# A change to a kernel

A Trainium2 kernel in Tile for eight cores. Each change is traced through the code before it is run; then its result is given, and at the end why.

## The inputs

From the reference program:

~~~python
D_MODEL = 1024
BATCH = 1
SEQ = 512
DEPTH = 2
HEAD_DIM = 64
N_EVEN = (DEPTH + 1) // 2
N_ODD = DEPTH // 2
NORM_EPS = 1e-6
D_FF = ((8 * D_MODEL // 3 + 255) // 256) * 256
POOL_WINDOWS = (2, 4, 8, 16)
POOL_GROUPS = len(POOL_WINDOWS)
POOL_WIDTH = D_MODEL // 4
POOL_GC = POOL_WIDTH // POOL_GROUPS
ATTN_Q_HEADS = (3 * D_MODEL // 4) // HEAD_DIM
ATTN_KV_HEADS = ATTN_Q_HEADS // 3
GQA_GROUP = ATTN_Q_HEADS // ATTN_KV_HEADS
WINDOW = 128
ATTN_BLOCK = 128
ROPE_THETA = 10000.0
EVEN_IN = POOL_WIDTH + (ATTN_Q_HEADS + 2 * ATTN_KV_HEADS) * HEAD_DIM
EVEN_MIX = POOL_WIDTH + ATTN_Q_HEADS * HEAD_DIM
CONV_CH = D_MODEL // 2
CONV_K = 31
SSM_INNER = D_MODEL
SSM_HEAD_DIM = 64
SSM_HEADS = SSM_INNER // SSM_HEAD_DIM
SSM_GROUPS = 4
SSM_STATE = 128
SSM_CONV = 4
SSM_CHUNK = 128
SSM_XBC = SSM_INNER + 2 * SSM_GROUPS * SSM_STATE
ODD_IN = 2 * CONV_CH + SSM_INNER + SSM_XBC + 2 * SSM_HEADS
ODD_MIX = CONV_CH + SSM_INNER
~~~

## The kernel

This version passes the check below. Parts that the changes do not touch are left out, as marked.

~~~python
import numpy as np
import concourse.bass as bass
from concourse import mybir
BF = mybir.dt.bfloat16
F32 = mybir.dt.float32
I32 = mybir.dt.int32
AF = mybir.ActivationFunctionType
OP = mybir.AluOpType
AX = mybir.AxisListType
GROUPS = [list(range(8))]
P = 128
D = 1024
EPS = 1e-6
# ... lines 14 to 35 left out
def _tables():
# ... lines 37 to 39 left out
    cos = np.tile(np.cos(ang).T, (4, 1)).astype(np.float32)
    sin = np.tile(np.sin(ang).T, (4, 1)).astype(np.float32)
    t["kcs"] = np.stack([cos, sin], 1)
    q = np.zeros((2, P, 2, 2, P), np.float32)
    mask = np.zeros((2, P, 2, 384), np.float32)
    for par in range(2):
        for b in range(2):
            tok = _own_tokens(b, par)
            q[par, :, b, 0] = cos[:, tok] * 0.125
            q[par, :, b, 1] = sin[:, tok] * 0.125
            keys = 128 * b + np.arange(384)
            mask[par, :, b] = np.where(np.abs(tok[:, None] - keys[None]) <= 128, 0.0, NEG)
    t["qcs"] = q
    t["mask"] = mask
    rot = np.zeros((P, P), np.float32)
    for base in (0, 64):
        for i in range(32):
            rot[base + 32 + i, base + i] = -1.0
            rot[base + i, base + 32 + i] = 1.0
    t["rot"] = rot
    pm = np.zeros((4, 2, P, 2, 3, P), np.float32)
    for g, w in enumerate((2, 4, 8, 16)):
# ... lines 62 to 66 left out
        for par in range(2):
            for b in range(2):
                cols = full[128 * b:128 * b + 384][:, _own_tokens(b, par)]
                pm[g, par, :, b] = cols.reshape(3, P, P).transpose(1, 0, 2)
    t["pm"] = pm
    k = np.arange(P)
    tri = np.stack([(k[:, None] <= k[None]), (k[:, None] >= k[None])], 1).astype(np.float32)
    t["tri"] = tri
    t["trineg"] = np.where(tri > 0, 0.0, NEG).astype(np.float32)
    t["ident2"] = np.tile(np.eye(64, dtype=np.float32), (2, 1))
    t["ident"] = np.eye(P, dtype=np.float32)
# ... lines 78 to 84 stand in the diff
    nc = tc.nc
    V, A, G, T, SY = nc.vector, nc.scalar, nc.gpsimd, nc.tensor, nc.sync
    out = outs[0]
    import ml_dtypes
    tabs = _tables()
    def inline(name, arr, dt):
        a = arr.astype(ml_dtypes.bfloat16) if dt == BF else arr.astype(np.float32)
        return nc.inline_tensor(np.ascontiguousarray(a), name="tab_" + name)
# ... lines 93 to 96 left out
    W = es.enter_context(tc.sbuf_pool(name="w", bufs=1))
    EV = contextlib.ExitStack()
    X = es.enter_context(tc.sbuf_pool(name="x", bufs=2))
    TMP = es.enter_context(tc.sbuf_pool(name="tmp", bufs=2))
    E_ = EV.enter_context(tc.sbuf_pool(name="even", bufs=1))
    cur = [W]
    PGU = es.enter_context(tc.psum_pool(name="pgu", bufs=3))
    PDN = es.enter_context(tc.psum_pool(name="pdn", bufs=3))
    PSM = es.enter_context(tc.psum_pool(name="psm", bufs=2))
    def wtile(shape, dt, name):
        return cur[0].tile(shape, dt, name=name, tag=name)
    def load(name, shape, dt, src, eng=SY):
# ... lines 109 to 117 stand in the diff
    def release(n, after=None):
# ... lines 119 to 126 stand in the diff
        return t
    xtok = []
    for b in range(2):
        t = wtile([32, D], BF, f"xtok{b}")
        dma(t[:], ins["x"][0, bass.ds(pid * 32 + 256 * b, 32), :])
        xtok.append(t)
    ident = load("ident", [P, P], BF, inline("ident", tabs["ident"], BF)[:])
    nwr = load("nwr", [96, P], BF, ins["norm_w"].rearrange("l n (j p) -> (l n j) p", p=P))
    ffw = {}
    def load_ffn(l, i):
        t = W.tile([P, 8704], BF, name=f"fw{l}{i}", tag=f"fw{i}")
        for k, n in enumerate(("ffn_w_gate", "ffn_w_up")):
            w = ins[n][l, i].rearrange("(j p) f -> p j f", p=P)
            for hh in range(2):
                o = k * 2816 + hh * 1408
                dma(t[:, o:o + 1408].rearrange("p (j f) -> p j f", j=4), w[:, 4 * hh:4 * hh + 4])
        wd = t[:, 5632:8704].rearrange("p (c d) -> p c d", c=3)
        dma(wd[:, 0, :], ins["ffn_w_down"][l, i, 0:128, :])
        dma(wd[:, 1, :], ins["ffn_w_down"][l, i, 128:256, :])
        dma(wd[0:96, 2, :], ins["ffn_w_down"][l, i, 256:352, :])
        ffw[(l, i)] = t
    load_ffn(0, 0)
    release(100)
    ones = wtile([P, P], BF, "ones")
    V.memset(ones[:], 1.0 / 1024.0)
    onesc = wtile([64, 64], BF, "onesc")
# ... lines 153 to 158 stand in the diff
    V.tensor_copy(out=nwh[:].rearrange("p n j -> p (n j)"), in_=pnw[:])
    for n in (1, 5, 7, 11):
        V.tensor_scalar(out=nwh[:, n, :], in0=nwh[:, n, :], scalar1=0.5, scalar2=None, op0=OP.mult)
    ww = wtile([P, 5, 8], F32, "ww")
    nwp = nwh[:].rearrange("p (k two) j -> p k two j", two=2)
    V.tensor_tensor(out=ww[:], in0=nwp[:, 0:5, 1, :], in1=nwp[:, 1:6, 0, :], op=OP.mult)
    cur[0] = E_
    evw = ins["ev_w_in"][0].rearrange("(j p) c -> p j c", p=P)
    wkk = wtile([P, 8, 128], BF, "wkk")
    wvu = wtile([P, 8, 128], BF, "wvu")
    for h in range(2):
        dma(wkk[:, :, h * 64:h * 64 + 64], evw[:, :, bass.ds(grp * 64 + 1024, 64)])
    dma(wvu[:, :, 0:64], evw[:, :, bass.ds(grp * 64 + 1280, 64)])
    dma(wvu[:, :, 64:128], evw[:, :, bass.ds(grp * 64, 64)])
    wq = wtile([P, 8, 192], BF, "wq")
    dma(wq[:, 0:4], evw[:, 0:4, bass.ds(grp * 192 + 256, 192)])
    dma(wq[:, 4:8], evw[:, 4:8, bass.ds(grp * 192 + 256, 192)])
    rot = load("rot", [P, P], BF, inline("rot", tabs["rot"], BF)[:])
    kcs = load("kcs", [P, 2, 512], BF, inline("kcs", tabs["kcs"], BF)[:])
    qcs = wtile([P, 2, 2, P], F32, "qcs")
    dma(qcs[:], inline("qcs", tabs["qcs"].reshape(2, P, -1), F32)[bass.ds(par, 1)].rearrange("o p (b c t) -> (o p) b c t", b=2, c=2))
    pm = wtile([P, 2, 3, P], BF, "pm")
    dma(pm[:], inline("pm", tabs["pm"].reshape(8, P, -1), BF)[bass.ds(pid, 1)].rearrange("o p (b c t) -> (o p) b c t", b=2, c=3))
    mask = wtile([P, 2, 384], BF, "mask")
    dma(mask[:], inline("mask", tabs["mask"].reshape(2, P, -1), BF)[bass.ds(par, 1)].rearrange("o p (b k) -> (o p) b k", b=2))
    sinkb = load("sinkb", [P, 3], BF, ins["ev_sink"][0:1, :].broadcast_to([P, 3]))
    poolw = load("poolw", [64, 64], BF, ins["ev_pool_w"][0, 0])
    pscale = load("pscale", [64, 1], BF, ins["ev_pool_scale"].rearrange("o c -> c o"))
    wo = wtile([P, 2, D], BF, "wo")
    dma(wo[:, 0, :], ins["ev_w_out"][0, bass.ds(grp * 192 + 256, 128), :])
    dma(wo[0:64, 1, :], ins["ev_w_out"][0, bass.ds(grp * 192 + 384, 64), :])
    dma(wo[64:128, 1, :], ins["ev_w_out"][0, bass.ds(grp * 64, 64), :])
    n_even = len(pending)
    load_ffn(0, 1)
    cur[0] = W
    keep, pending[:] = list(pending), []
    odw = ins["od_w_in"][0].rearrange("(j p) c -> p j c", p=P)
    rows = wtile([32, P], BF, "rows")
    V.memset(rows[:], 0.0)
    cw = ins["ssm_conv_w"][0]
    cb = ins["ssm_conv_b"]
    for s, off in enumerate((pid * 128, grp * 128 + 1024, grp * 128 + 1536)):
        dma(rows[4 * s:4 * s + 4, :], cw[:, bass.ds(off, 128)])
        dma(rows[12 + s:13 + s, :], cb[:, bass.ds(off, 128)])
    dwr = wtile([16, P], BF, "dwr")
    V.memset(dwr[:], 0.0)
    dwsrc = ins["cv_dw_w"][0]
    dma(dwr[0:15, :], dwsrc[0:30, :].rearrange("(i t) c -> i (t c)", t=2))
    dma(dwr[15:16, 0:64], dwsrc[30:31, :])
    vrow = wtile([32, P], BF, "vrow")
    V.memset(vrow[:], 0.0)
    dma(vrow[0:8, :], ins["ssm_norm_w"].rearrange("o (r p) -> (o r) p", p=P))
    dma(vrow[8:16, 0:64], ins["cv_ln_g"].rearrange("o (r p) -> (o r) p", p=64))
    dma(vrow[16:24, 0:64], ins["cv_ln_b"].rearrange("o (r p) -> (o r) p", p=64))
    dma(vrow[24:25, 0:64], ins["cv_dw_b"][:, :])
    alog = load("alog", [P, 2, 2], BF, ins["ssm_A_log"][0:1].broadcast_to([P, 2, 2]))
    dtb = load("dtb", [P, 2, 2], BF, ins["ssm_dt_bias"][0:1].broadcast_to([P, 2, 2]))
    dsk = wtile([P, 1], BF, "dsk")
    for h in range(2):
        dma(dsk[64 * h:64 * h + 64, :], ins["ssm_D"][0:1, h:h + 1].broadcast_to([64, 1]))
    tri = load("tri", [P, 2, P], F32, inline("tri", tabs["tri"], F32)[:])
    trib = load("trib", [P, 2, P], BF, inline("trib", tabs["tri"], BF)[:])
    identf = load("identf", [4, 4], F32, inline("identf", tabs["ident"][:4, :4], F32)[:])
    trineg = load("trineg", [P, 2, P], BF, inline("trineg", tabs["trineg"], BF)[:])
    ident2 = load("ident2", [P, 64], BF, inline("ident2", tabs["ident2"], BF)[:])
    n_small = len(pending)
    wab = wtile([P, 8, 128], BF, "wab")
    dma(wab[:, :, 0:64], odw[:, :, bass.ds(pid * 64, 64)])
    dma(wab[:, :, 64:128], odw[:, :, bass.ds(pid * 64 + 512, 64)])
    wz = wtile([P, 8, 128], BF, "wz")
    wxbc = wtile([P, 8, 3, 128], BF, "wxbc")
    for hh in range(2):
        js = slice(4 * hh, 4 * hh + 4)
        dma(wz[:, js], odw[:, js, bass.ds(pid * 128 + 1024, 128)])
        dma(wxbc[:, js, 0, :], odw[:, js, bass.ds(pid * 128 + 2048, 128)])
        dma(wxbc[:, js, 1, :], odw[:, js, bass.ds(grp * 128 + 3072, 128)])
        dma(wxbc[:, js, 2, :], odw[:, js, bass.ds(grp * 128 + 3584, 128)])
    wdt = wtile([P, 8, 4], BF, "wdt")
    dma(wdt[:, :, 0:2], odw[:, :, bass.ds(pid * 2 + 4096, 2)])
    dma(wdt[:, :, 2:4], odw[:, :, bass.ds(pid * 2 + 4112, 2)])
    odd_pending, pending[:] = list(pending), keep
    odo = wtile([P, 12, D], BF, "odo")
    odo_y, odo_g = odo[:, 0:8], odo[:, 8:12]
    def load_odo():
        for r in range(12):
            lo = 512 + r * 128 if r < 8 else (r - 8) * 128
            dma(odo[:, r, :], ins["od_w_out"][0, lo:lo + 128, :])
    def alltoall(dst, src, pattern, stream):
        with tc.collective(replica_groups=GROUPS, shared_outs=[dst], sems=1, stream=stream) as cc:
# ... lines 248 to 433 stand in the diff
            mm(pp[:64, :], VU[:, b + kb, 64:128], pm[:, b, kb, :], kb == 0, kb == 2)
        pl = TMP.tile([64, P], BF, name="pl", tag="pl")
        V.tensor_copy(out=pl[:], in_=pp[:64, :])
# ... lines 437 to 442 stand in the diff
            lo = 64 * (h % 2)
            mm(sc[:], Q[b][h // 2][lo:lo + 64, :], KT[lo:lo + 64, b * 128:b * 128 + 384], True, False)
            mm(sc[:], ident[:], mask[:, b, :], False, True)
            mx = TMP.tile([P, 1], F32, name="mx", tag="mx")
            V.tensor_reduce(out=mx[:], in_=sc[:], axis=AX.X, op=OP.max)
            ng = TMP.tile([P, 1], F32, name="ng", tag="ng")
            V.tensor_scalar(out=ng[:], in0=mx[:], scalar1=sinkf[:, h:h + 1], scalar2=-1.0, op0=OP.max, op1=OP.mult)
            pr = TMP.tile([P, 384], BF, name="pr", tag="prb")
            dn = TMP.tile([P, 1], F32, name="dnm", tag="dnm")
            A.activation(pr[:], sc[:], AF.Exp, bias=ng[:], accum_out=dn[:])
            es_ = TMP.tile([P, 1], F32, name="es", tag="es")
            A.activation(es_[:], sinkf[:, h:h + 1], AF.Exp, bias=ng[:])
# ... lines 455 to 464 stand in the diff
            if kb == 1:
                A.activation(pt[:], pts[kb][:], AF.Copy)
            else:
                V.tensor_copy(out=pt[:], in_=pts[kb][:])
            mm(po[:64], VU[:, b + kb, 0:64], pt[:], kb == 0, kb == 2)
# ... lines 470 to 475 stand in the diff
            ps = PDN.tile([P, 4, P], F32, name="eo", tag="dn")
            for jj in range(4):
                for c in range(2):
                    mm(ps[:, jj, :], wov[:, c, 4 * jq + jj, :], mix[:, c, :], c == 0, c == 1)
            o = snd[:, :, 4 * jq:4 * jq + 4, :].rearrange("p s j t -> p j s t")
            i = ps[:].rearrange("p j (s t) -> p j s t", s=8)
            if jq:
                V.tensor_copy(out=o, in_=i)
            else:
# ... lines 485 to 530 stand in the diff
    GT = wtile([P, 544], BF, "GT")
    V.memset(GT[:], 0.0)
    XP = wtile([P, 3, 516], BF, "XP")
    V.memset(XP[:], 0.0)
    ZS = wtile([P, 512], BF, "ZS")
    dtr = wtile([P, 4, 4], F32, "dtr")
    def odd_in(b):
        xb = xn[b]
        ps = PGU.tile([P, 2, 256], F32, name="oab", tag="gu")
        for i, w in enumerate((wab, wz)):
            for j in range(8):
                mm(ps[:, i, :], w[:, j, :], xb[:, :, j, :], j == 0, j == 7)
        th = TMP.tile([64, 256], BF, name="th", tag="th")
        A.activation(th[:], ps[64:128, 0, :], AF.Tanh, scale=0.5)
        c0 = 15 + 256 * b
        V.scalar_tensor_tensor(out=GT[0:64, c0:c0 + 256], in0=th[:], scalar=1.0, in1=ps[0:64, 0, :], op0=OP.add, op1=OP.mult)
        V.scalar_tensor_tensor(out=GT[64:128, c0 - 1:c0 + 255], in0=th[:], scalar=1.0, in1=ps[0:64, 0, :], op0=OP.add, op1=OP.mult)
        A.activation(ZS[:, b * 256:b * 256 + 256], ps[:, 1, :], AF.Silu)
        for s in range(3):
            p2 = PGU.tile([P, 256], F32, name="oxb", tag="gu")
            for j in range(8):
                mm(p2[:], wxbc[:, j, s, :], xb[:, :, j, :], j == 0, j == 7)
            V.tensor_copy(out=XP[:, s, 2 + b * 256:258 + b * 256], in_=p2[:])
        pd = PSM.tile([P, 2, 4], F32, name="pd", tag="sm")
        pdt = PSM.tile([4, 256], F32, name="pdt", tag="sm")
        for j in range(8):
            mm(pdt[:], wdt[:, j, :], xb[:, :, j, :], j == 0, j == 7)
        dtT = TMP.tile([4, 256], F32, name="dtT", tag="dtT")
        V.tensor_copy(out=dtT[:], in_=pdt[:])
        for i in range(2):
            mm(pd[:, i, :], dtT[:, i * 128:i * 128 + 128], identf[:], True, True)
        V.tensor_tensor(out=dtr[:, 2 * b:2 * b + 2, :], in0=pd[:], in1=dtbf[:].unsqueeze(1).to_broadcast([P, 2, 4]), op=OP.add)
    for b in range(2):
        odd_in(b)
    pc = PDN.tile([P, 512], F32, name="pc", tag="dn")
    for i in range(16):
        mm(pc[:64, :], DW[:, i, :], GT[:, 2 * i:2 * i + 512], i == 0, i == 15)
    cvs = wtile([64, 8, 2, 32], BF, "cvs")
    A.activation(cvs[:].rearrange("p s b t -> p b s t"), pc[:64, :].rearrange("p (b s t) -> p b s t", b=2, s=8), AF.Identity, bias=vec[0:64, 72:73])
    cvr = wtile([64, 8, 64], BF, "cvr")
    alltoall(cvr[:], cvs[:].rearrange("p s b t -> p s (b t)"), "R p S f -> S p R f", "s0")
    XBC = [wtile([P, 512], BF, f"xbc{s}") for s in range(3)]
    for s in range(3):
        ps = PGU.tile([P, 512], F32, name="c4", tag="gu")
        for k in range(4):
            mm(ps[:], CW[:, 4 * s + k, :], XP[:, s, k:k + 512], k == 0, k == 3)
        A.activation(XBC[s][:], ps[:], AF.Silu, bias=vec[:, 12 + s:13 + s])
# ... lines 578 to 580 left out
    A.preload_act_table_set("natural_log_exp_and_others")
    aneg = wtile([P, 2, 2], F32, "aneg")
    A.activation(aneg[:], alog[:], AF.Exp)
    V.tensor_scalar(out=aneg[:], in0=aneg[:], scalar1=-1.0, scalar2=None, op0=OP.mult)
    ab = t16("ab")
    V.scalar_tensor_tensor(out=ab[:], in0=dtr[:], scalar=-1.0, in1=dtr[:], op0=OP.mult, op1=OP.max)
    ex = t16("ex")
    A.activation(ex[:], ab[:], AF.Exp, scale=-1.0)
    ln = t16("ln")
    A.activation(ln[:], ex[:], AF.Ln, bias=1.0)
    dt = t16("dt")
    V.scalar_tensor_tensor(out=dt[:], in0=dtr[:], scalar=0.0, in1=ln[:], op0=OP.max, op1=OP.add)
    av = t16("av")
    V.tensor_tensor(out=av[:], in0=dt[:], in1=aneg[:].rearrange("p d h -> p (d h)").unsqueeze(1).to_broadcast([P, 4, 4]), op=OP.mult)
    ahi = t16("ahi", BF)
    V.tensor_copy(out=ahi[:], in_=av[:])
    alo = t16("alo", BF)
    V.tensor_tensor(out=alo[:], in0=av[:], in1=ahi[:], op=OP.subtract)
    nhi = t16("nhi", BF)
    V.tensor_scalar(out=nhi[:], in0=ahi[:], scalar1=-1.0, scalar2=None, op0=OP.mult)
    nlo = t16("nlo", BF)
    V.tensor_scalar(out=nlo[:], in0=alo[:], scalar1=-1.0, scalar2=None, op0=OP.mult)
# ... lines 603 to 607 left out
    V.tensor_copy(out=tot[:], in_=pa[:, 0])
    dec = t16("dec")
    V.tensor_tensor(out=dec[:], in0=tot[:], in1=pa[:, 1], op=OP.subtract)
    A.activation(dec[:], dec[:], AF.Exp)
    V.tensor_tensor(out=dec[:], in0=dec[:], in1=dt[:], op=OP.mult)
# ... lines 613 to 625 left out
        V.tensor_tensor(out=Xdt[:, d], in0=xv4, in1=dt[:, :, 2 * d:2 * d + 2].unsqueeze(3).to_broadcast([P, 4, 2, 64]), op=OP.mult)
        V.tensor_tensor(out=Xst[:, :, d], in0=xv4, in1=dec[:, :, 2 * d:2 * d + 2].unsqueeze(3).to_broadcast([P, 4, 2, 64]), op=OP.mult)
    pcb = PDN.tile([P, 4, P], F32, name="pcb", tag="dn")
    for c in range(4):
        mm(pcb[:, c, :], BT[:, c * 128:c * 128 + 128], CT[:, c * 128:c * 128 + 128], True, True)
    CBT = wtile([P, 4, P], BF, "CBT")
    A.activation(CBT[:], pcb[:], AF.Copy)
    pst = [PDN.tile([P, 2, 2, P], F32, name="pst", tag="dn") for _ in range(2)]
    for c in range(4):
        mm(pst[c // 2][:, c % 2].rearrange("p d q -> p (d q)"), Btok[:, c, :], Xst[:, c].rearrange("p d h q -> p (d h q)"), True, True)
    prev = wtile([P, 2, 4, P], F32, "prev")
    prevb = wtile([P, 2, 4, P], BF, "prevb")
    for d in range(2):
        order = (0, 1, 2) if d == 0 else (3, 2, 1)
        step = 1 if d == 0 else -1
        for n, c in enumerate(order):
            st = pst[c // 2][:, c % 2, d, :]
            if n == 0:
                V.tensor_copy(out=prev[:, d, c + step, :], in_=st)
            else:
                for h in range(2):
                    V.scalar_tensor_tensor(out=prev[:, d, c + step, 64 * h:64 * h + 64], in0=prev[:, d, c, 64 * h:64 * h + 64], scalar=cdk[:, c, 2 * d + h:2 * d + h + 1], in1=st[:, 64 * h:64 * h + 64], op0=OP.mult, op1=OP.add)
        lo = 1 if d == 0 else 0
        V.tensor_copy(out=prevb[:, d, lo:lo + 3, :], in_=prev[:, d, lo:lo + 3, :])
    ML, CS = {}, {}
    for d in range(2):
        for h in range(2):
            col = 2 * d + h
            pl = PGU.tile([P, 4, P], F32, name="pl", tag="gu")
            for c in range(4):
                mm(pl[:, c, :], ahi[:, c, col:col + 1].to_broadcast([P, P]), trib[:, d, :], True, False)
                mm(pl[:, c, :], alo[:, c, col:col + 1].to_broadcast([P, P]), trib[:, d, :], False, True)
            ee = TMP.tile([P, 512], BF, name="ee", tag="ee")
            A.activation(ee[:], pl[:].rearrange("p c l -> p (c l)"), AF.Exp)
# ... lines 660 to 662 left out
            pl2 = PGU.tile([P, 4, P], F32, name="pl2", tag="gu")
            for c in range(4):
                mm(pl2[:, c, :], ahi[:, c, col:col + 1].to_broadcast([P, P]), trib[:, d, :], True, False)
                mm(pl2[:, c, :], alo[:, c, col:col + 1].to_broadcast([P, P]), trib[:, d, :], False, False)
                mm(pl2[:, c, :], trib[:, d, :], nhi[:, c, col:col + 1].to_broadcast([P, P]), False, False)
                mm(pl2[:, c, :], trib[:, d, :], nlo[:, c, col:col + 1].to_broadcast([P, P]), False, False)
                mm(pl2[:, c, :], ident[:], trineg[:, d, :], False, True)
            le = TMP.tile([P, 512], BF, name="le", tag="le")
            A.activation(le[:], pl2[:].rearrange("p c l -> p (c l)"), AF.Exp)
# ... lines 672 to 674 left out
    py = PSM.tile([P, 512], F32, name="py2", tag="sm")
    for c in range(4):
        cs_ = slice(c * 128, c * 128 + 128)
        mm(py[:, cs_], DS[:], xT[:, cs_], True, False)
        for h in range(2):
            o = py[64 * h:64 * h + 64, cs_]
            for d in range(2):
                if (d == 0 and c > 0) or (d == 1 and c < 3):
                    mm(o, prevb[:, d, c, 64 * h:64 * h + 64], CS[d, h][:, cs_], False, False)
                mm(o, Xdt[:, d, c, h, :], ML[d, h][:, c, :], False, d == 1)
    ysn = wtile([P, 8, 2, 32], BF, "ysn")
    V.tensor_tensor(out=ysn[:].rearrange("p s b t -> p b s t"), in0=py[:].rearrange("p (b s t) -> p b s t", b=2, s=8), in1=ZS[:].rearrange("p (b s t) -> p b s t", b=2, s=8), op=OP.mult)
    yrc = wtile([P, 8, 64], BF, "yrc")
    alltoall(yrc[:], ysn[:].rearrange("p s b t -> p s (b t)"), "R p S f -> S p R f", "s1")
    pmu = PSM.tile([P, 64], F32, name="pmu", tag="sm")
    for r in range(8):
        mm(pmu[:64, :], onesc[:], cvr[:, r, :], r == 0, r == 7)
    xc = wtile([64, 8, 64], F32, "xc")
# ... lines 693 to 700 stand in the diff
    xcv = xc[:].rearrange("p (r two) t -> p two r t", two=2)
    for two in range(2):
        A.activation(GP[64 * two:64 * two + 64], xcv[:, two], AF.Silu)
    sqy = wtile([P, 8, 64], BF, "sqy")
# ... lines 705 to 713 stand in the diff
    for j in range(8):
        for r in range(4):
# ... lines 716 to 731 stand in the diff
            og = W.tile([P, 8704], BF, name="og1", tag="fw0")[0:32, 0:8192].rearrange("p (r d) -> p r d", r=8)
        else:
# ... lines 734 to 736 stand in the diff
~~~

## The check

Each version is built for the chip and then run in the instruction-level simulator with its race detector on. The run must end, and the outputs must be finite and agree with the reference within bounds. A version can fail by a data race, a semaphore race, a deadlock, NaN or inf, wrong values, a read of memory that it has not written, or a refusal by the build. The simulator fills memory that was never written with NaN and refuses most reads of bytes that still belong to an earlier tile. Tile gives a tile its slot at its first write; tiles of one tag take their slots in the order in which the code first writes them, while other ready work may be reordered; a deadlock over slots is found when the kernel is built.

## Change 1, to the kernel above

~~~diff
--- before.py
+++ after.py
@@ -78,7 +78,9 @@
     return t
 def kernel(tc, ins, outs):
     import contextlib
+    E = mybir.EngineType
     with contextlib.ExitStack() as es:
+        es.enter_context(tc.manual_schedule(engines={E.PE, E.DVE, E.Activation}))
         _body(tc, ins, outs, es)
 def _body(tc, ins, outs, es):
     import contextlib
@@ -109,9 +111,15 @@
         t = wtile(shape, dt, name)
         eng.dma_start(out=t[:], in_=src)
         return t
+    last = [None]
     def mm(o, l, r, start, stop, **k):
-        return T.matmul(o, lhsT=l, rhs=r, start=start, stop=stop, **k)
+        last[0] = T.matmul(o, lhsT=l, rhs=r, start=start, stop=stop, **k)
+        return last[0]
+    def tr(o, i, idn):
+        last[0] = T.transpose(o, i, idn)
+        return last[0]
     pending = []
+    clk = {"pe": 0.0, "dma": 0.0}
     def dma(o, i):
         pending.append((o, i))
     SYNC = mybir.DependencyInfo(mybir.DependencyClass.Sync, mybir.DependencyReason.DATA)
@@ -119,8 +127,44 @@
         for _ in range(min(n, len(pending))):
             o, i = pending.pop(0)
             d = SY.dma_start(out=o, in_=i)
+            size = 1
+            for k in o.shape:
+                size *= k
+            clk["dma"] = max(clk["dma"], clk["pe"]) + max(0.1, size * 2 / 330e3)
             if after is not None:
                 tc.add_manual_dep(d.ins, after.ins.name, SYNC, reason="load pacing")
+    def need(tile):
+        while any(o.tensor is tile.tensor for o, _ in pending):
+            release(1, last[0])
+    def pace():
+        while pending and last[0] is not None and clk["dma"] <= clk["pe"] + 0.2:
+            release(1, last[0])
+    def run(threads):
+        state = [[g, clk["pe"], 1, None] for g in threads]
+        recent = None
+        while state:
+            best = None
+            for st in state:
+                if st[3] is not None and not st[3]():
+                    continue
+                start = max(clk["pe"], st[1])
+                key = (round(start, 3), -st[2], st is not recent, st[1])
+                if best is None or key < best[0]:
+                    best = (key, st)
+            assert best is not None
+            st = best[1]
+            clk["pe"] = max(clk["pe"], st[1])
+            try:
+                dur, lat, prio, cond = next(st[0])
+            except StopIteration:
+                state.remove(st)
+                continue
+            clk["pe"] += dur
+            st[1], st[2], st[3] = clk["pe"] + lat, prio, cond
+            recent = st
+            pace()
+    def seg(dur, lat=0.0, prio=0, cond=None):
+        return dur, lat, prio, cond
     def load(name, shape, dt, src):
         t = wtile(shape, dt, name)
         dma(t[:], src)
@@ -153,6 +197,8 @@
     V.memset(onesc[:], 1.0 / 512.0)
     onesf = wtile([P, P], F32, "onesf")
     V.memset(onesf[:], 1.0)
+    epsr = wtile([1, 64], F32, "epsr")
+    V.memset(epsr[:], EPS)
     pnw = PSM.tile([P, 96], BF, name="pnw", tag="sm")
     T.transpose(pnw[:], nwr[:], ident[:96, :96])
     nwh = wtile([P, 12, 8], F32, "nwh")
@@ -248,186 +294,229 @@
             (recv,) = cc.sems
             inc = cc.remote_dma_broadcast_einops(dst, src, remote_sem=recv, rearrange=pattern)
             cc.wait_inc(recv, inc, acquire=[dst])
+        clk["dma"] = max(clk["dma"], clk["pe"]) + 2.0
     def allgather(dst, src, pattern, stream):
         with tc.collective(replica_groups=GROUPS, shared_outs=[dst], sems=1, stream=stream) as cc:
             (recv,) = cc.sems
             inc = cc.remote_dma_broadcast_einops(dst, src, remote_sem=recv, repeat=pattern)
             cc.wait_inc(recv, inc, acquire=[dst])
-    def rstd(sq, n=8, ones_t=None, np_=P, width=32):
+    def sumsq(sq, eps, n=8, ones_t=None, np_=P, width=32):
         ps = PSM.tile([P, 64], F32, name="st", tag="sm")
         o = ones if ones_t is None else ones_t
         w_ = (slice(0, np_), slice(0, width))
+        mm(ps[w_], onesf[0:1, :np_], eps[0:1, 0:width], True, False)
         for j in range(n):
-            mm(ps[w_], o[:np_, :np_], sq[:np_, j, :], j == 0, j == n - 1)
-        r = TMP.tile([P, 64], F32, name="r", tag="r")
-        ms = TMP.tile([P, 64], F32, name="ms", tag="ms")
-        V.tensor_scalar(out=ms[w_], in0=ps[w_], scalar1=EPS, scalar2=None, op0=OP.add)
-        y = TMP.tile([P, 64], F32, name="y", tag="y")
-        V.tensor_scalar(out=y[w_].bitcast(I32), in0=ms[w_].bitcast(I32), scalar1=-0.5, scalar2=float(0x5F3759DF), op0=OP.mult, op1=OP.add)
-        for it in range(2):
-            a = TMP.tile([P, 64], F32, name="na", tag="na")
-            V.scalar_tensor_tensor(out=a[w_], in0=y[w_], scalar=-0.5, in1=y[w_], op0=OP.mult, op1=OP.mult)
-            V.tensor_tensor(out=a[w_], in0=a[w_], in1=ms[w_], op=OP.mult)
-            o_ = r if it else TMP.tile([P, 64], F32, name="y1", tag="y1")
-            V.scalar_tensor_tensor(out=o_[w_], in0=a[w_], scalar=1.5, in1=y[w_], op0=OP.add, op1=OP.mult)
-            y = o_
+            mm(ps[w_], o[:np_, :np_], sq[:np_, j, :], False, j == n - 1)
+        return ps
+    def rsq(ps, np_=P, width=32, r=None):
+        w_ = (slice(0, np_), slice(0, width))
+        def t(name):
+            return TMP.tile([P, 64], F32, name=name, tag=name)[w_]
+        y, yq, b, c, d = t("y"), t("yq"), t("nb"), t("ncc"), t("nd")
+        r = t("r") if r is None else r
+        V.tensor_scalar(out=y.bitcast(I32), in0=ps[w_].bitcast(I32), scalar1=-0.5, scalar2=float(0x5F3759DF), op0=OP.mult, op1=OP.add)
+        V.tensor_tensor(out=b, in0=ps[w_], in1=y, op=OP.mult)
+        V.tensor_scalar(out=yq, in0=y, scalar1=0.375, scalar2=None, op0=OP.mult)
+        V.tensor_tensor(out=c, in0=b, in1=y, op=OP.mult)
+        V.scalar_tensor_tensor(out=d, in0=c, scalar=-10.0 / 3.0, in1=c, op0=OP.add, op1=OP.mult)
+        V.scalar_tensor_tensor(out=r, in0=d, scalar=5.0, in1=yq, op0=OP.add, op1=OP.mult)
         return r
     def bc_t(w, t):
         return w.unsqueeze(2).to_broadcast([P, 8, t])
     def bc_j(r, n=8):
         return r.unsqueeze(1).to_broadcast([r.shape[0], n, r.shape[1]])
     def gather(snd, b):
-        xn = X.tile([P, 8, 8, 32], BF, name="xn", tag=f"xn{b}", bufs=1)
-        allgather(xn[:], snd, "R p j t -> S p R j t", f"s{b}")
-        return xn
-    def prenorm_send(x, nidx, b):
+        xg = X.tile([P, 8, 8, 32], BF, name="xn", tag=f"xn{b}", bufs=1)
+        allgather(xg[:], snd, "R p j t -> S p R j t", f"s{b}")
+        return xg
+    def square(x):
         sq = TMP.tile([P, 8, 32], BF, name="sq", tag="sq")
-        A.activation(sq[:], x[:], AF.Square)
-        xw = TMP.tile([P, 8, 32], F32, name="xw", tag="xw")
-        V.tensor_tensor(out=xw[:], in0=x[:], in1=bc_t(nwh[:, nidx, :], 32), op=OP.mult)
-        r = rstd(sq)
-        snd = TMP.tile([P, 8, 32], BF, name="agsnd", tag=f"agsnd{b}", bufs=2)
-        V.tensor_tensor(out=snd[:], in0=xw[:], in1=bc_j(r[:, 0:32]), op=OP.mult)
-        return gather(snd[:], b)
+        A.activation(sq[:], x, AF.Square)
+        return sq
+    def tile32(name):
+        return TMP.tile([P, 8, 32], F32, name=name, tag=name)
     def send_scale(x, b):
-        sq = TMP.tile([P, 8, 32], BF, name="sq", tag="sq")
-        A.activation(sq[:], x[:], AF.Square)
-        r = rstd(sq)
+        ps = sumsq(square(x), epsr)
         rs = TMP.tile([P, 32], F32, name="rs", tag=f"rs{b}")
-        V.tensor_copy(out=rs[:], in_=r[:, 0:32])
+        rsq(ps, r=rs[:])
         ra = X.tile([P, 8, 32], F32, name="ra", tag=f"ra{b}")
         allgather(ra[:], rs[:], "R p t -> S p R t", f"r{b}")
-        return ra
-    def postnorm(m, x, nidx, b):
-        sq = TMP.tile([P, 8, 32], BF, name="sq", tag="sq")
-        A.activation(sq[:], m, AF.Square)
-        mw = TMP.tile([P, 8, 32], F32, name="mw", tag="mw")
+        ex = X.tile([P, 32], F32, name="epsx", tag=f"epsx{b}")
+        V.tensor_scalar(out=ex[0:1, :], in0=ps[0:1, 0:32], scalar1=EPS, scalar2=None, op0=OP.mult)
+        return ra, ex
+    def postnorm(m, nidx, b, eps):
+        sq = square(m)
+        mw = tile32("mw")
         V.tensor_tensor(out=mw[:], in0=m, in1=bc_t(nwh[:, nidx, :], 32), op=OP.mult)
-        r = rstd(sq)
-        t = TMP.tile([P, 8, 32], F32, name="t", tag="t")
-        V.tensor_tensor(out=t[:], in0=mw[:], in1=bc_j(r[:, 0:32]), op=OP.mult)
+        yield seg(0.86, 0.4, 1)
+        r = rsq(sumsq(sq, eps))
+        t = tile32("t")
+        V.tensor_tensor(out=t[:], in0=mw[:], in1=bc_j(r), op=OP.mult)
         xo = X.tile([P, 8, 32], F32, name="xs", tag=f"xs{b}")
-        V.tensor_tensor(out=xo[:], in0=t[:], in1=x[:], op=OP.add)
-        return xo
-    def into_ffn(m, x, nidx, b):
-        sq = TMP.tile([P, 8, 32], BF, name="sq", tag="sq")
-        A.activation(sq[:], m, AF.Square)
-        mww = TMP.tile([P, 8, 32], F32, name="mww", tag="mww")
+        V.tensor_tensor(out=xo[:], in0=t[:], in1=x[b][:], op=OP.add)
+        x[b] = xo
+    def into_mixer(m, nidx, b, eps):
+        yield from postnorm(m, nidx, b, eps)
+        sq = square(x[b][:])
+        xw = tile32("xw")
+        V.tensor_tensor(out=xw[:], in0=x[b][:], in1=bc_t(nwh[:, nidx + 1, :], 32), op=OP.mult)
+        yield seg(0.3, 2.5, 1)
+        r = rsq(sumsq(sq, epsr))
+        snd = TMP.tile([P, 8, 32], BF, name="agsnd", tag=f"agsnd{b}", bufs=2)
+        V.tensor_tensor(out=snd[:], in0=xw[:], in1=bc_j(r), op=OP.mult)
+        xn[b] = gather(snd[:], b)
+        yield seg(0.3, 4.2, 0)
+    def into_ffn(m, nidx, b, eps, first=0.86):
+        sq = square(m)
+        mww, mw, xw = tile32("mww"), tile32("mw"), tile32("xw")
         V.tensor_tensor(out=mww[:], in0=m, in1=bc_t(ww[:, nidx // 2, :], 32), op=OP.mult)
-        xw = TMP.tile([P, 8, 32], F32, name="xw", tag="xw")
-        V.tensor_tensor(out=xw[:], in0=x[:], in1=bc_t(nwh[:, nidx + 1, :], 32), op=OP.mult)
-        mw = TMP.tile([P, 8, 32], F32, name="mw", tag="mw")
         V.tensor_tensor(out=mw[:], in0=m, in1=bc_t(nwh[:, nidx, :], 32), op=OP.mult)
-        r = rstd(sq)
-        t = TMP.tile([P, 8, 32], F32, name="t", tag="t")
-        V.tensor_tensor(out=t[:], in0=mww[:], in1=bc_j(r[:, 0:32]), op=OP.mult)
+        yield seg(first, 0.4, 1)
+        ps = sumsq(sq, eps)
+        V.tensor_tensor(out=xw[:], in0=x[b][:], in1=bc_t(nwh[:, nidx + 1, :], 32), op=OP.mult)
+        r = rsq(ps)
+        t = tile32("t")
+        V.tensor_tensor(out=t[:], in0=mww[:], in1=bc_j(r), op=OP.mult)
         snd = TMP.tile([P, 8, 32], BF, name="agsnd", tag=f"agsnd{b}", bufs=2)
         V.tensor_tensor(out=snd[:], in0=t[:], in1=xw[:], op=OP.add)
-        xn = gather(snd[:], b)
-        t2 = TMP.tile([P, 8, 32], F32, name="t2", tag="t2x")
-        V.tensor_tensor(out=t2[:], in0=mw[:], in1=bc_j(r[:, 0:32]), op=OP.mult)
+        xg = gather(snd[:], b)
+        t2 = tile32("t2x")
+        V.tensor_tensor(out=t2[:], in0=mw[:], in1=bc_j(r), op=OP.mult)
         xo = X.tile([P, 8, 32], F32, name="xs", tag=f"xs{b}")
-        V.tensor_tensor(out=xo[:], in0=t2[:], in1=x[:], op=OP.add)
-        return xo, (xn, send_scale(xo, b))
-    def ffn(b, key, xr, loads=(0, 0, 0, 0, 0, 0, 0)):
-        xn, ra = xr
+        V.tensor_tensor(out=xo[:], in0=t2[:], in1=x[b][:], op=OP.add)
+        x[b] = xo
+        yield seg(0.3, 2.9, 1)
+        xn[b] = (xg, *send_scale(xo[:], b))
+        yield seg(0.3, 2.5, 0)
+    def ffn(b, key):
+        xg, ra, epsx = xn[b]
         fw = ffw[key]
-        assert not any(o.tensor is fw.tensor for o, _ in pending), key
+        need(fw)
         rb = ra[:].rearrange("p r t -> p (r t)")
         h = X.tile([P, 3, 256], BF, name="h", tag="h")
         for f in range(3):
             M = MS[f]
-            ps = PGU.tile([P, 2, 256], F32, name="gu", tag="gu")
+            pgu = [PGU.tile([P, 256], F32, name="gu", tag="gu") for g in range(2)]
             for g in range(2):
                 for j in range(8):
                     o = g * 2816 + j * 352 + f * 128
-                    k = mm(ps[:, g, :], fw[:, o:o + 128], xn[:, :, j, :], j == 0, j == 7)
-            gr = TMP.tile([P, 256], F32, name="gr", tag="gr")
-            V.tensor_tensor(out=gr[:M], in0=ps[:M, 0, :], in1=rb[:M], op=OP.mult)
-            sg = TMP.tile([P, 256], BF, name="sg", tag="sg")
-            A.activation(sg[:M], gr[:M], AF.Silu)
-            ur = TMP.tile([P, 256], BF, name="ur", tag="ur")
-            V.tensor_tensor(out=ur[:M], in0=ps[:M, 1, :], in1=rb[:M], op=OP.mult)
-            V.tensor_tensor(out=h[:M, f, :], in0=sg[:M], in1=ur[:M], op=OP.mult)
-            release(loads[f], k)
+                    mm(pgu[g][:], fw[:, o:o + 128], xg[:, :, j, :], j == 0, j == 7)
+                if g == 0:
+                    gr = TMP.tile([P, 256], F32, name="gr", tag="gr")
+                    V.tensor_tensor(out=gr[:M], in0=pgu[0][:M], in1=rb[:M], op=OP.mult)
+                    sg = TMP.tile([P, 256], BF, name="sg", tag="sg")
+                    A.activation(sg[:M], gr[:M], AF.Silu)
+                else:
+                    V.tensor_tensor(out=h[:M, f, :], in0=sg[:M], in1=pgu[1][:M], op=OP.mult)
+                yield seg(0.86)
         snd = X.tile([P, 8, 8, 32], BF, name="rssnd", tag=f"rssnd{b}", bufs=1)
         wdv = fw[:, 5632:8704].rearrange("p (c j q) -> p c j q", c=3, j=8)
-        for jp in range(4):
-            ps = PDN.tile([P, 2, 256], F32, name="dn", tag="dn")
+        pd = [None] * 4
+        def down(jp, fs):
             for jj in range(2):
-                for f in range(3):
+                for f in fs:
                     M = MS[f]
-                    k = mm(ps[:, jj, :], wdv[:M, f, 2 * jp + jj, :], h[:M, f, :], f == 0, f == 2)
-            o = snd[:, :, 2 * jp:2 * jp + 2, :].rearrange("p s j t -> p j s t")
-            i = ps[:].rearrange("p j (s t) -> p j s t", s=8)
-            if jp == 3:
+                    mm(pd[jp][:, jj, :], wdv[:M, f, 2 * jp + jj, :], h[:M, f, :], f == 0 and jj == 0, f == 2)
+        def evict(jp, jj, eng):
+            o = snd[:, :, 2 * jp + jj[0]:2 * jp + jj[-1] + 1, :].rearrange("p s j t -> p j s t")
+            i = pd[jp][:, jj[0]:jj[-1] + 1].rearrange("p j (s t) -> p j s t", s=8)
+            if eng is V:
                 V.tensor_copy(out=o, in_=i)
             else:
                 A.activation(o, i, AF.Copy)
-            release(loads[3 + jp], k)
+        for jp in range(3):
+            pd[jp] = PDN.tile([P, 2, 256], F32, name="dn", tag="dn")
+            down(jp, (0, 1))
+            yield seg(0.43)
+        for jp in range(3):
+            down(jp, (2,))
+            evict(jp, (0, 1), A if jp != 1 else V)
+            yield seg(0.22)
+        pd[3] = PDN.tile([P, 2, 256], F32, name="dn", tag="dn")
+        down(3, (0, 1, 2))
+        evict(3, (0,), A)
+        evict(3, (1,), V)
         rcv = X.tile([P, 8, 256], BF, name="rsrcv", tag=f"rsrcv{b}", bufs=1)
         alltoall(rcv[:], snd[:].rearrange("p s j t -> p s (j t)"), "R p S f -> S p R f", f"s{b}")
+        yield seg(0.65, 2.9, 1)
         pm_ = PSM.tile([P, 8, 32], F32, name="sum", tag="sm")
         for r in range(8):
             mm(pm_[:].rearrange("p j t -> p (j t)"), ident[:], rcv[:, r, :], r == 0, r == 7)
-        return pm_[:]
+        return pm_[:], epsx
     x = []
     for b in range(2):
         pt = PSM.tile([P, 8, 32], BF, name="xt", tag="sm")
         xv = xtok[b][:].rearrange("t (j p) -> t j p", j=8)
         for j in range(8):
-            T.transpose(pt[:, j, :], xv[:, j, :], ident[:32, :32])
+            tr(pt[:, j, :], xv[:, j, :], ident[:32, :32])
         xs = X.tile([P, 8, 32], F32, name="xs", tag=f"xs{b}")
         V.tensor_copy(out=xs[:], in_=pt[:])
         x.append(xs)
     xn = [None, None]
-    for b in range(2):
+    def begin(b):
         snd = TMP.tile([P, 8, 32], BF, name="agsnd", tag=f"agsnd{b}", bufs=2)
         V.tensor_tensor(out=snd[:], in0=x[b][:], in1=bc_t(nwh[:, 0, :], 32), op=OP.mult)
-        xn[b] = (gather(snd[:], b), send_scale(x[b], b))
-    for b in range(2):
-        m = ffn(b, (0, 0), xn[b], (2, 2, 2, 1, 1, 1, 0) if b == 0 else (2, 2, 2, 1, 1, 1, 0))
-        x[b] = postnorm(m, x[b], 1, b)
-        xn[b] = prenorm_send(x[b], 2, b)
+        xg = gather(snd[:], b)
+        yield seg(0.1, 0.4, 1)
+        xn[b] = (xg, *send_scale(x[b][:], b))
+        yield seg(0.3, 3.0, 0)
+        m, eps = yield from ffn(b, (0, 0))
+        yield from into_mixer(m, 1, b, eps)
     cur[0] = E_
     pscf = wtile([64, 1], F32, "pscf")
-    V.tensor_copy(out=pscf[:], in_=pscale[:])
     sinkf = wtile([P, 3], F32, "sinkf")
-    V.tensor_copy(out=sinkf[:], in_=sinkb[:])
     KT = wtile([P, 512], BF, "KT")
     VU = wtile([P, 4, 128], BF, "VU")
     Q = [[wtile([P, P], BF, f"q{b}0"), wtile([64, P], BF, f"q{b}1")] for b in range(2)]
-    def rope(o, ps, n, cos, sin, width):
-        raw = TMP.tile([P, 256], BF, name="raw", tag="raw")
-        A.activation(raw[:n, :width], ps, AF.Copy)
-        pr = PSM.tile([P, 256], F32, name="pr", tag="sm")
-        mm(pr[:n, :width], rot[:n, :n], raw[:n, :width], True, True)
-        t1 = TMP.tile([P, 256], F32, name="t1", tag="t1")
-        V.tensor_tensor(out=t1[:n, :width], in0=ps, in1=cos, op=OP.mult)
-        t2 = TMP.tile([P, 256], F32, name="t2", tag="t2")
-        V.tensor_tensor(out=t2[:n, :width], in0=pr[:n, :width], in1=sin, op=OP.mult)
-        V.tensor_tensor(out=o, in0=t1[:n, :width], in1=t2[:n, :width], op=OP.add)
+    done = set()
     def even_in(b):
         xb = xn[b]
-        ps = PGU.tile([P, 2, 256], F32, name="kv", tag="gu")
-        for i, w in enumerate((wkk, wvu)):
-            for j in range(8):
-                k = mm(ps[:, i, :], w[:, j, :], xb[:, :, j, :], j == 0, j == 7)
-            release(2, k)
-        rope(KT[:, b * 256:b * 256 + 256], ps[:, 0, :], P, kcs[:, 0, b * 256:b * 256 + 256], kcs[:, 1, b * 256:b * 256 + 256], 256)
+        for t in (wkk, wvu, wq, rot, kcs, qcs):
+            need(t)
+        raws = []
+        def raw(ps, n, width):
+            r = TMP.tile([P, 256], BF, name="raw", tag="raw", bufs=3)
+            A.activation(r[:n, :width], ps, AF.Copy)
+            return r
+        def rope(o, ps, r, n, cos, sin, width):
+            pr = PSM.tile([P, 256], F32, name="pr", tag="sm")
+            mm(pr[:n, :width], rot[:n, :n], r[:n, :width], True, True)
+            t1 = TMP.tile([P, 256], F32, name="t1", tag="t1")
+            V.tensor_tensor(out=t1[:n, :width], in0=ps, in1=cos, op=OP.mult)
+            t2 = TMP.tile([P, 256], F32, name="t2", tag="t2")
+            V.tensor_tensor(out=t2[:n, :width], in0=pr[:n, :width], in1=sin, op=OP.mult)
+            V.tensor_tensor(out=o, in0=t1[:n, :width], in1=t2[:n, :width], op=OP.add)
+        pk, pv = [PGU.tile([P, 256], F32, name="kv", tag="gu") for _ in range(2)]
+        for j in range(8):
+            mm(pk[:], wkk[:, j, :], xb[:, :, j, :], j == 0, j == 7)
+        rk = raw(pk[:], P, 256)
+        yield seg(0.86)
+        for j in range(8):
+            mm(pv[:], wvu[:, j, :], xb[:, :, j, :], j == 0, j == 7)
         vu = TMP.tile([P, 256], BF, name="vu", tag="vu")
-        A.activation(vu[:], ps[:, 1, :], AF.Copy)
-        pt = PSM.tile([P, 2, 128], BF, name="vt", tag="sm")
-        for i in range(2):
-            T.transpose(pt[:, i, :], vu[:, i * 128:i * 128 + 128], ident[:])
-        V.tensor_copy(out=VU[:, 2 * b:2 * b + 2, :], in_=pt[:])
+        A.activation(vu[:], pv[:], AF.Copy)
+        yield seg(0.86)
         pq = PGU.tile([P, 2, P], F32, name="pq", tag="gu")
         for i, (lo, n) in enumerate(((0, 128), (128, 64))):
             for j in range(8):
                 mm(pq[:n, i, :], wq[:, j, lo:lo + n], xb[:, :, j, bass.ds(ppar * 16, 16)], j == 0, j == 7)
+        rq = [raw(pq[:n, i, :], n, P) for i, n in enumerate((128, 64))]
+        yield seg(1.0)
+        rope(KT[:, b * 256:b * 256 + 256], pk[:], rk, P, kcs[:, 0, b * 256:b * 256 + 256], kcs[:, 1, b * 256:b * 256 + 256], 256)
+        pt = PSM.tile([P, 2, 128], BF, name="vt", tag="sm")
+        for i in range(2):
+            tr(pt[:, i, :], vu[:, i * 128:i * 128 + 128], ident[:])
+        V.tensor_copy(out=VU[:, 2 * b:2 * b + 2, :], in_=pt[:])
         for i, n in enumerate((128, 64)):
-            rope(Q[b][i][:], pq[:n, i, :], n, qcs[:n, b, 0, :], qcs[:n, b, 1, :], P)
+            rope(Q[b][i][:], pq[:n, i, :], rq[i], n, qcs[:n, b, 0, :], qcs[:n, b, 1, :], P)
+        done.add(f"in{b}")
+        yield seg(0.5, 1.5, 0, lambda: {"in0", "in1"} <= done and (b == 0 or "attn0" in done))
     def even_attn(b):
+        for t in (pm, mask, sinkb, poolw, pscale, wo):
+            need(t)
+        if b == 0:
+            V.tensor_copy(out=pscf[:], in_=pscale[:])
+            V.tensor_copy(out=sinkf[:], in_=sinkb[:])
         mix = X.tile([P, 2, P], BF, name="mix", tag="mix")
         pp = PSM.tile([P, P], F32, name="pp", tag="sm")
         for kb in range(3):
@@ -437,6 +526,7 @@
         py = PSM.tile([P, P], F32, name="py", tag="sm")
         mm(py[:64, :], poolw[:], pl[:], True, True)
         V.tensor_scalar(out=mix[64:128, 1, :], in0=py[:64, :], scalar1=pscf[:], scalar2=None, op0=OP.mult)
+        pns = []
         pts = [PDN.tile([P, 3, P], BF, name="pts", tag="dn") for _ in range(3)]
         for h in range(3):
             sc = PGU.tile([P, 384], F32, name="sc", tag="gu")
@@ -455,10 +545,14 @@
             V.tensor_tensor(out=dn[:], in0=dn[:], in1=es_[:], op=OP.add)
             rd = TMP.tile([P, 1], F32, name="rd", tag="rd")
             V.reciprocal(out=rd[:], in_=dn[:])
-            pn = TMP.tile([P, 384], BF, name="pn", tag="pn")
+            pn = TMP.tile([P, 384], BF, name="pn", tag="pn", bufs=3)
             V.tensor_scalar(out=pn[:], in0=pr[:], scalar1=rd[:], scalar2=None, op0=OP.mult)
+            pns.append(pn)
+            yield seg(0.33, 0.0, 1)
+        for h in range(3):
             for kb in range(3):
-                T.transpose(pts[kb][:, h, :], pn[:, kb * 128:kb * 128 + 128], ident[:])
+                tr(pts[kb][:, h, :], pns[h][:, kb * 128:kb * 128 + 128], ident[:])
+            yield seg(0.2, 0.5, 1)
         po = PSM.tile([P, 3, P], F32, name="po", tag="sm")
         for kb in range(3):
             pt = TMP.tile([P, 3, P], BF, name="pt", tag="pt")
@@ -470,6 +564,8 @@
         V.tensor_copy(out=mix[0:64, 0, :], in_=po[:64, 0, :])
         A.activation(mix[64:128, 0, :], po[:64, 1, :], AF.Copy)
         V.tensor_copy(out=mix[0:64, 1, :], in_=po[:64, 2, :])
+        done.add(f"attn{b}")
+        yield seg(0.6, 0.6, 1)
         snd = X.tile([P, 8, 8, 16], BF, name="essnd", tag=f"essnd{b}", bufs=1)
         wov = wo[:].rearrange("p c (j q) -> p c j q", j=8)
         for jq in range(2):
@@ -485,46 +581,53 @@
                 A.activation(o, i, AF.Copy)
         rcv = X.tile([P, 8, 8, 16], BF, name="esrcv", tag=f"esrcv{b}", bufs=1)
         alltoall(rcv[:].rearrange("p r j t -> p r (j t)"), snd[:].rearrange("p s j t -> p s (j t)"), "R p S f -> S p R f", f"s{b}")
+        yield seg(1.0, 2.6, 1)
         pm_ = PSM.tile([P, 8, 2, 16], F32, name="esum", tag="sm")
         for q in range(2):
             for g in range(4):
                 mm(pm_[:, :, q, :], ident[:], rcv[:, 2 * g + q, :, :], g == 0, g == 3)
         return pm_[:].rearrange("p j q t -> p j (q t)")
-    for b in range(2):
-        even_in(b)
     load_ffn(1, 0)
     pending.extend(odd_pending)
     load_odo()
-    for b in range(2):
-        m = even_attn(b)
-        x[b], xn[b] = into_ffn(m, x[b], 3, b)
-    for b in range(2):
-        m = ffn(b, (0, 1), xn[b], (4, 4, 4, 3, 3, 3, 0))
-        x[b], xn[b] = into_ffn(m, x[b], 5, b)
-    cur[0] = W
-    pt = PSM.tile([P, 128], BF, name="vt1", tag="sm")
-    T.transpose(pt[:, 0:32], rows[:], ident[:32, :32])
-    T.transpose(pt[:, 32:48], dwr[:], ident[:16, :16])
-    T.transpose(pt[:, 48:80], vrow[:], ident[:32, :32])
-    vec = wtile([P, 80], F32, "vec")
-    V.tensor_copy(out=vec[:], in_=pt[:, 0:80])
-    CW = wtile([P, 12, P], BF, "CW")
-    V.tensor_tensor(out=CW[:], in0=ident[:].unsqueeze(1).to_broadcast([P, 12, P]), in1=vec[:, 0:12].unsqueeze(2).to_broadcast([P, 12, P]), op=OP.mult)
-    DW = wtile([P, 16, 64], BF, "DW")
-    dwh = wtile([P, 16], F32, "dwh")
-    V.tensor_scalar(out=dwh[:], in0=vec[:, 32:48], scalar1=0.5, scalar2=None, op0=OP.mult)
-    V.tensor_tensor(out=DW[:], in0=ident2[:].unsqueeze(1).to_broadcast([P, 16, 64]), in1=dwh[:].unsqueeze(2).to_broadcast([P, 16, 64]), op=OP.mult)
-    dskf = wtile([P, 1], F32, "dskf")
-    V.tensor_copy(out=dskf[:], in_=dsk[:])
-    DS = wtile([P, P], BF, "DS")
-    V.tensor_scalar(out=DS[:], in0=ident[:], scalar1=dskf[:], scalar2=None, op0=OP.mult)
-    dtbf = wtile([P, 4], F32, "dtbf")
-    V.tensor_copy(out=dtbf[:], in_=dtb[:].rearrange("p a b -> p (a b)"))
-    load_ffn(1, 1)
-    for b in range(2):
-        m = ffn(b, (1, 0), xn[b], (2, 2, 2, 1, 1, 1, 1))
-        x[b] = postnorm(m, x[b], 7, b)
-        xn[b] = prenorm_send(x[b], 8, b)
+    def first(b):
+        yield from begin(b)
+        yield from even_in(b)
+        m = yield from even_attn(b)
+        yield from into_ffn(m, 3, b, epsr, 0.5)
+        m, eps = yield from ffn(b, (0, 1))
+        yield from into_ffn(m, 5, b, eps)
+        done.add(f"f01{b}")
+        if b:
+            odd_prep()
+            load_ffn(1, 1)
+        m, eps = yield from ffn(b, (1, 0))
+        yield from into_mixer(m, 7, b, eps)
+    def odd_prep():
+        nonlocal vec, CW, DW, DS, dtbf
+        for t in (rows, dwr, vrow, dsk, dtb, ident2):
+            need(t)
+        cur[0] = W
+        pt = PSM.tile([P, 128], BF, name="vt1", tag="sm")
+        T.transpose(pt[:, 0:32], rows[:], ident[:32, :32])
+        T.transpose(pt[:, 32:48], dwr[:], ident[:16, :16])
+        T.transpose(pt[:, 48:80], vrow[:], ident[:32, :32])
+        vec = wtile([P, 80], F32, "vec")
+        V.tensor_copy(out=vec[:], in_=pt[:, 0:80])
+        CW = wtile([P, 12, P], BF, "CW")
+        V.tensor_tensor(out=CW[:], in0=ident[:].unsqueeze(1).to_broadcast([P, 12, P]), in1=vec[:, 0:12].unsqueeze(2).to_broadcast([P, 12, P]), op=OP.mult)
+        DW = wtile([P, 16, 64], BF, "DW")
+        dwh = wtile([P, 16], F32, "dwh")
+        V.tensor_scalar(out=dwh[:], in0=vec[:, 32:48], scalar1=0.5, scalar2=None, op0=OP.mult)
+        V.tensor_tensor(out=DW[:], in0=ident2[:].unsqueeze(1).to_broadcast([P, 16, 64]), in1=dwh[:].unsqueeze(2).to_broadcast([P, 16, 64]), op=OP.mult)
+        dskf = wtile([P, 1], F32, "dskf")
+        V.tensor_copy(out=dskf[:], in_=dsk[:])
+        DS = wtile([P, P], BF, "DS")
+        V.tensor_scalar(out=DS[:], in0=ident[:], scalar1=dskf[:], scalar2=None, op0=OP.mult)
+        dtbf = wtile([P, 4], F32, "dtbf")
+        V.tensor_copy(out=dtbf[:], in_=dtb[:].rearrange("p a b -> p (a b)"))
+    vec = CW = DW = DS = dtbf = None
+    run([first(0), first(1)])
     release(100)
     EV.close()
     cur[0] = es.enter_context(tc.sbuf_pool(name="odd", bufs=1, reuse_waits="tile"))
@@ -693,8 +796,8 @@
     V.tensor_tensor(out=xc[:], in0=cvr[:], in1=bc_j(pmu[:64, :]), op=OP.subtract)
     sqc = wtile([64, 8, 64], BF, "sqc")
     A.activation(sqc[:], xc[:], AF.Square)
-    rc = rstd(sqc, 8, onesc, 64, 64)
-    V.tensor_tensor(out=xc[:], in0=xc[:], in1=bc_j(rc[:64, 0:64]), op=OP.mult)
+    rc = rsq(sumsq(sqc, epsr, 8, onesc, 64, 64), 64, 64)
+    V.tensor_tensor(out=xc[:], in0=xc[:], in1=bc_j(rc), op=OP.mult)
     V.tensor_tensor(out=xc[:], in0=xc[:], in1=vec[0:64, 56:64].unsqueeze(2).to_broadcast([64, 8, 64]), op=OP.mult)
     V.tensor_tensor(out=xc[:], in0=xc[:], in1=vec[0:64, 64:72].unsqueeze(2).to_broadcast([64, 8, 64]), op=OP.add)
     GP = wtile([P, 4, 64], BF, "GP")
@@ -705,9 +808,9 @@
     A.activation(sqy[:], yrc[:], AF.Square)
     yw = wtile([P, 8, 64], F32, "yw")
     V.tensor_tensor(out=yw[:], in0=yrc[:], in1=bc_t(vec[:, 48:56], 64), op=OP.mult)
-    ry = rstd(sqy, 8, None, P, 64)
+    ry = rsq(sumsq(sqy, epsr, 8, None, P, 64), P, 64)
     YN = wtile([P, 8, 64], BF, "YN")
-    V.tensor_tensor(out=YN[:], in0=yw[:], in1=bc_j(ry[:, 0:64]), op=OP.mult)
+    V.tensor_tensor(out=YN[:], in0=yw[:], in1=bc_j(ry), op=OP.mult)
     po = PDN.tile([P, 8, 64], F32, name="po2", tag="dn")
     ogv = odo_g.rearrange("p r (j q) -> p r j q", j=8)
     oyv = odo_y.rearrange("p r (j q) -> p r j q", j=8)
@@ -716,16 +819,16 @@
             mm(po[:, j, :], ogv[:, r, j, :], GP[:, r, :], r == 0, False)
         for r in range(8):
             mm(po[:, j, :], oyv[:, r, j, :], YN[:, r, :], False, r == 7)
-    for b in range(2):
-        x[b], xn[b] = into_ffn(po[:, :, 32 * b:32 * b + 32], x[b], 9, b)
-    for b in range(2):
-        m = ffn(b, (1, 1), xn[b])
-        x[b] = postnorm(m, x[b], 11, b)
+    def final(b):
+        yield from into_ffn(po[:, :, 32 * b:32 * b + 32], 9, b, epsr, 0.1)
+        m, eps = yield from ffn(b, (1, 1))
+        yield from postnorm(m, 11, b, eps)
         xb = TMP.tile([P, 8, 32], BF, name="xb", tag="xb")
         V.tensor_copy(out=xb[:], in_=x[b][:])
+        yield seg(0.3, 2.5, 1)
         pt = PSM.tile([32, 8, P], BF, name="ot", tag="sm")
         for j in range(8):
-            T.transpose(pt[:, j, :], xb[:, j, :], ident[:])
+            tr(pt[:, j, :], xb[:, j, :], ident[:])
         ot = W.tile([32, D], BF, name="ot", tag=f"xtok{b}")
         V.tensor_copy(out=ot[:].rearrange("t (j p) -> t j p", j=8), in_=pt[:])
         if b:
@@ -734,3 +837,5 @@
             og = W.tile([P, 12, D], BF, name="og0", tag="odo")[0:32, 0:8, :]
         allgather(og, ot[:], "R p d -> S p R d", f"s{b}")
         SY.dma_start(out=out[0, b * 256:b * 256 + 256, :].rearrange("(r t) d -> t r d", t=32), in_=og)
+        yield seg(0.5, 0, 1)
+    run([final(0), final(1)])
~~~

### Trace

1. The diff, hunk by hunk.
- `kernel` enters `tc.manual_schedule` for PE, DVE and Activation.
- `mm`/`tr` record `last[0]`. `clk`, `need`, `pace`, `run` and `seg` are a build-time interleaver of Python generators.
- `epsr` [1,64] F32 is new.
- `rstd` becomes `sumsq` (tag "sm") plus `rsq` (tags y, yq, nb, ncc, nd, r).
- `send_scale` also returns `epsx`. `postnorm`, `into_mixer` and `into_ffn` become generators.
- `ffn` uses one "gu" tile per matrix, and three of its four "dn" tiles are written across yields.
- `even_in` holds "gu" tiles across yields. `even_attn` separates the scores from the transposes into `pts` (tag "dn").
- `first(0)`, `first(1)`, `final(0)` and `final(1)` are run interleaved, and `odd_prep` moves inside `first(1)`.
- The odd block's norms use the new functions.

2. `sumsq` operands. `mm(ps[w_], onesf[0:1, :np_], eps[0:1, 0:width], True, False)` contracts one partition of 1.0 against eps, so it adds eps on every output row. `onesf` and `epsr` are set by `V.memset` before the first use. The later matmuls into the same region have start False, so they accumulate where the first one set the bits. Nothing fails here.

3. `rsq` arithmetic. With c = ms·y², d = (c − 10/3)c, and r = (d + 5)·0.375y = y(1.875 − 1.25c + 0.375c²). That is the third-order step for 1/sqrt, and it is 1 at c = 1. Each DVE instruction has at most one PSUM tensor (`ps[w_]`), within the limit of one PSUM input that the Trainium skill gives in its PSUM page.

4. Dropping the up-scale. `h` now uses `pgu[1]` without `rb`, so the output is m/r. Its mean square is scaled by 1/r² = ms(x) + eps, and `epsx` is EPS times exactly that sum (`ps[0:1, 0:32]`). The post-norm is therefore unchanged in value. The first-row slice fits `eps[0:1, 0:width]`.

5. `down`'s flag `f == 0 and jj == 0`. The tile [P,2,256] F32 is 2 KiB, one bank. The first matmul clears the bank's bits. The jj = 1, f = 0 matmul finds clear bits and overwrites; f = 1 and f = 2 then add. The f = 2 call arrives in a later segment and still adds to set bits. By these bits the values hold.

6. Can "gu" tiles held across yields block the other thread? `even_in` keeps `pk` and `pq` across yields, two of the three slots. Its first three yields have latency 0 and priority 0, and `st is not recent` prefers the running thread on ties. Only a priority-1 segment of the other thread can cut in. At that stage the other thread is in `into_mixer`, which takes only "sm" tiles and reads them in the segment that writes them, or it waits at the end of its own `even_in`. No third party asks for "gu" while they are held.

7. The same question for `ffn`'s "dn" tiles against `begin`'s own segments and `into_mixer`: those again use "sm" only. During `ffn(b, (0, 0))` nothing else wants "dn".

8. Now "dn" in attention. `PDN` has `bufs=3`. `pts = [PDN.tile([P, 3, P], BF, ...) for _ in range(3)]` takes three tiles, all first written by h = 0 of `tr(pts[kb][:, h, :], ...)` for kb 0..2. From that segment on all three slots are occupied. Their readers, the `pt` copies, come after all three h transposes. Each h ends with `yield seg(0.2, 0.5, 1)`, so the thread is not ready for 0.5 after h = 0.

9. Which other thread can run then? The last yield of `even_in` carries `lambda: {"in0", "in1"} <= done and (b == 0 or "attn0" in done)`. So thread 0 runs attention alone, with thread 1 blocked. Its h = 0, 1, 2 transposes are consecutive and it passes. Then it executes `done.add(f"attn{b}")` and `yield seg(0.6, 0.6, 1)`. Call the clock after that T. Thread 0's ready time is T + 0.6, and its next segment is the `eo` projection.

10. Thread 1 by hand. Its ready time is 1.5 after its own `even_in`. Thread 0's attention alone spans 3·0.33 + 3·(0.2 + 0.5) + 0.6 = 3.69, so thread 1 is ready at T and its condition is now true. It starts at T, before T + 0.6.
- Score h = 0: clock T + 0.33.
- Score h = 1: clock T + 0.66. Thread 0 is now ready too, both at priority 1; the recent thread wins.
- Score h = 2: clock T + 0.99, the same tie, thread 1 again.
- Transposes h = 0: clock T + 1.19, and thread 1's ready time becomes T + 1.69.
- Thread 0 has start T + 1.19, the smaller key, so it is chosen.

11. What thread 0 emits there: `ps = PDN.tile([P, 4, P], F32, name="eo", tag="dn")` and its matmuls. The order in the code on PE is: nine-part transposes' h = 0 third (writes all three `pts`), then `eo` matmuls, then h = 1 and h = 2 transposes. `eo` needs a "dn" slot. The three latest holders are thread 1's `pts`, and earlier "dn" tiles are already displaced by them.

12. Is there a way out? The first `pts` release needs `A.activation(pt[:], pts[kb][:], AF.Copy)` or `V.tensor_copy(out=pt[:], in_=pts[kb][:])`, which read all three h columns. Those need the h = 1 and h = 2 transposes on PE, which stand behind `eo`. `tc.manual_schedule(engines={E.PE, E.DVE, E.Activation})` names PE, and the whole interleaver has a purpose only if code order is kept there. The Trainium skill says, in its TensorE page, that MATMULs stay in program order and only LDWEIGHTS is pulled ahead, so hardware does not reorder them either. The cycle is closed: `eo` waits for `pts`, and `pts` waits for transposes behind `eo`.

13. Could durations shift the choice? The numbers are build-time constants. Inside attention `pace` changes only `clk["dma"]`, and `alltoall` likewise. `need` only releases loads. The choice in step 10 does not depend on the run.

14. Remaining places. `odd_prep` runs `need` for its tiles, then sets `vec`, `CW`, `DW`, `DS` and `dtbf` through `nonlocal` before the odd block. `final` slices `po` (a "dn" tile) per b. Thread 1's slice is read in its first segment, which costs 0.1, and at most one slot is held by `po` until then. Neither is met earlier than step 11.

15. Forecast. Arithmetic and first writes hold where printed. The certain fault is the slot cycle on "dn": thread 1's three `pts` fill the pool between h = 0 and h = 1, and thread 0's `eo` matmuls are placed there in PE order. A deadlock over slots should be reported when the kernel is built. The remaining doubt is whether the manual schedule keeps PE strictly in code order.

Verdict before the run: it deadlocks (chance of passing: 12 in 100).

### Result

The version deadlocked.

~~~text
concourse.bass_interp.DeadlockException: Deadlock detected!
Tile eo_982 (needed by I-983, InstMatmult from kernel.py::116) is waiting for a slot of tag 'dn' of pool 'pdn' (bufs=3); all of that tag's slots are held by pts_923, pts_924, pts_925.
If the tiles on a line above must be live at the same time, raise bufs= for their tag or give some of them another tag.
Core 0, ins I-984, InstMatmult from kernel.py::116 deadlocked waiting for instruction I-983, InstMatmult from kernel.py::116 to start in instruction I-984
Core 0, ins I-985, InstMatmult from kernel.py::116 deadlocked waiting for instruction I-984, InstMatmult from kernel.py::116 to start in instruction I-985
Core 0, ins I-989, InstMatmult from kernel.py::116 deadlocked waiting for instruction I-984, InstMatmult from kernels/tile_own_1
~~~

## Why change 1 failed

Another version passed the same check. Against the failing version (the hunks that bear on the fault; one other is left out):

~~~diff
--- before.py
+++ after.py
@@ -564,7 +564,6 @@
         V.tensor_copy(out=mix[0:64, 0, :], in_=po[:64, 0, :])
         A.activation(mix[64:128, 0, :], po[:64, 1, :], AF.Copy)
         V.tensor_copy(out=mix[0:64, 1, :], in_=po[:64, 2, :])
-        done.add(f"attn{b}")
         yield seg(0.6, 0.6, 1)
         snd = X.tile([P, 8, 8, 16], BF, name="essnd", tag=f"essnd{b}", bufs=1)
         wov = wo[:].rearrange("p c (j q) -> p c j q", j=8)
@@ -581,6 +580,7 @@
                 A.activation(o, i, AF.Copy)
         rcv = X.tile([P, 8, 8, 16], BF, name="esrcv", tag=f"esrcv{b}", bufs=1)
         alltoall(rcv[:].rearrange("p r j t -> p r (j t)"), snd[:].rearrange("p s j t -> p s (j t)"), "R p S f -> S p R f", f"s{b}")
+        done.add(f"attn{b}")
         yield seg(1.0, 2.6, 1)
         pm_ = PSM.tile([P, 8, 2, 16], F32, name="esum", tag="sm")
         for q in range(2):
~~~

`manual_schedule` names `E.PE`, so PE keeps the order in which the code emits. `done.add("attn0")` stands before thread 0's `yield seg(0.6, 0.6, 1)`, and that opens thread 1's gate while thread 0's `eo` projection is still to come.

Call that clock T. Thread 1 emits its three scores (T+0.33, T+0.66, T+0.99) and its h = 0 transposes (T+1.19). It is then not ready until T+1.69. Those transposes first-write `pts[0..2]`, so all three "dn" slots are taken. Thread 0, ready since T+0.6, is chosen and emits `eo`, which needs a "dn" slot.

A `pts` tile is released only by its `pt` copy, which reads all three h columns. The h = 1 and h = 2 transposes stand behind `eo` on PE, so the cycle closes. The message names the pair: `eo_982` waits, and `pts_923, pts_924, pts_925` hold `bufs=3`.

The deciding rule is that a tile takes its slot at its first write, in code order per tag. It comes from the stated check and agrees with the message.

The repair drops the early `done.add` and puts it after the `eo` evictions and the `alltoall`. Both `eo` tiles are then emitted before thread 1 can write any `pts`. This cures the cause. Thread 0's next "dn" use, in `ffn`, lies several latencies later, after thread 1's transposes.

On a chip. The build stops while the instructions are being ordered, so no program exists and nothing reaches a chip.

The trace in hindsight. The trace reached the real cause. Steps 8 to 12 decided it; the clock values in steps 9 and 10 (3.69, T+1.19, T+1.69) recount correctly, and the message's holders match step 11.

Step 7 is false in "nothing else wants "dn"": the other thread's own `ffn(b, (0, 0))` also takes "dn" tiles. What keeps it out is the tie rule `st is not recent`, since consecutive `ffn` segments have latency 0 and equal priority.

Step 12 rested on a guess that the manual schedule keeps PE in code order; the deadlock result supports it. The arithmetic of steps 2 to 5 is not run in this version, because the build stopped first.

To carry over. When generators that share a fixed-order engine are interleaved, check for each gate flag which tiles of a tag the other thread can first-write before the flag-setter's next tile of that tag, and whether their readers then stand behind that tile.
